# Transformer layer with stick-breaking and windowed attention and 32-expert routing

A Trainium2 kernel in raw Bass, and a series of changes to it. Each change is traced through the code, then its result is given.

The kernel runs one instruction stream per engine, and counting semaphores give every order between them. The attention part computes stick-breaking and windowed heads unit by unit: the tensor engine fills `bank`, and the vector and scalar engines turn scores into weights. A loop over eight token tiles then projects, adds the residual, normalizes, and routes each token to four of 32 experts. The expert part loops over `n_items` items of up to 256 rows: gpsimd gathers rows by index, the tensor engine runs the two expert layers, the scalar engine writes gated rows to `y_sb`, and gpsimd adds them into `acc_dram` by indexed scatters. A last loop adds the gated down bias, normalizes and stores the output.

## The inputs

The reference program's inputs, by name, type and shape:

~~~text
x: float32 [1, 1024, 1024]
attn_norm: float32 [1, 1024]
w_in: float32 [1, 1024, 2304]
b_in: float32 [1, 2304]
sb_out_norm: float32 [1, 512]
sw_out_norm: float32 [1, 512]
sinks: float32 [1, 8]
rel_bias_table: float32 [32, 8]
w_out: float32 [1, 1024, 1024]
b_out: float32 [1, 1024]
ffn_norm: float32 [1, 1024]
w_router: float32 [1, 1024, 32]
b_router: float32 [1, 32]
w_gate_up: float32 [1, 32, 1024, 2048]
b_gate_up: float32 [1, 32, 2048]
w_down: float32 [1, 32, 1024, 1024]
b_down: float32 [1, 32, 1024]
final_norm: float32 [1024]
~~~

## The kernel

This version passes the check below. Parts that the changes do not touch are left out, as marked.

~~~python
from contextlib import ExitStack
import numpy as np
import concourse.bass as bass
from concourse import mybir
ALU = mybir.AluOpType
ACT = mybir.ActivationFunctionType
AX = mybir.AxisListType
F32 = mybir.dt.float32
BF16 = mybir.dt.bfloat16
I32 = mybir.dt.int32
U32 = mybir.dt.uint32
P = 128
D = 1024
S = 1024
KT = D // P
NT = S // P
HD = 64
NH = 8
FF = 1024
FT = FF // P
NE = 32
TOPK = 4
ITEM = 256
MAX_ITEMS = NE + S * TOPK // ITEM
NEG = -1.0e30
EPS = 1e-5
N_BUCKETS, MAX_DISTANCE = 32, 128
SPAN = 2 * P
REL = 384
LIMIT, ALPHA = 7.0, 1.702
LN_EXP_TABLES = 6
QK_CHUNKS, V_CHUNKS = 13, 5
CHUNKS = QK_CHUNKS + V_CHUNKS
W_SLOTS = 8
GU_SLOTS, DN_SLOTS = FT, FT // 2
C_ID, C_CAUSAL, C_TRI, C_IOTA = 0, P, 2 * P, 3 * P
C_TOK_HI = C_IOTA + ITEM
C_TOK_LO = C_TOK_HI + NT
C_PAD_ROW = C_TOK_LO + NT
C_HALF = C_PAD_ROW + 2
C_ITEM_NO = C_HALF + 1
N_OVER = MAX_ITEMS - NE
C_CODE = C_ITEM_NO + N_OVER
CONST_COLS = C_CODE + 3 * NE
def program(nc, x, attn_norm, w_in, b_in, sb_out_norm, sw_out_norm, sinks, rel_bias_table, w_out, b_out,
# ... lines 46 to 51 left out
    h2_dram = nc.dram_tensor("h2_rows", [S, D], F32).ap()
    acc_dram = nc.dram_tensor("residual_rows", [S + ITEM, D], F32).ap()
    rel_dram = nc.dram_tensor("rel_rows", [P, NH, REL], F32).ap()
    with ExitStack() as ctx:
        base = 16512
        KB = 1024
        def at(name, shape, dtype, offset):
            return nc.alloc_sbuf_tensor_at(name, shape, dtype, offset=base + offset)
        def sem(name):
            return ctx.enter_context(nc.semaphore(name))
        cst = at("cst", [P, CONST_COLS], F32, 0)
        o = (CONST_COLS * 4 + 31) // 32 * 32
        def keep(name, shape, dtype):
            nonlocal o
            n = int(np.prod(shape[1:])) * (2 if dtype == BF16 else 4)
            t = at(name, shape, dtype, o)
            o += (n + 31) // 32 * 32
            return t
# ... lines 70 to 92 left out
        R, M, W, X, Y, Z, V = (18 * KB, 114 * KB, 146 * KB, 178 * KB, 186 * KB, 194 * KB, 202 * KB)
# ... lines 94 to 128 left out
        GT = at("GT", [NE, S], F32, Y + 4 * KB)
# ... lines 130 to 151 left out
        rb_bc = keep("rb_bc", [P, NE], F32)
        maskf = keep("maskf", [P, NE], F32)
        assert o <= 18 * KB, o
        bank = ctx.enter_context(nc.psum_tensor("bank", [P, 8, 512], F32))
        ident = cst[:, C_ID:C_ID + P]
        def col(k):
            return st[:, k:k + 1]
        d_const = sem("d_const")
# ... lines 160 to 165 left out
        d_relw = sem("d_relw")
        d_swb = sem("d_swb")
        d_mix = sem("d_mix")
        d_wo = sem("d_wo")
        d_x2 = [sem(f"d_x2{k}") for k in range(2)]
        d_bout = sem("d_bout")
        d_tail = sem("d_tail")
        d_h2 = sem("d_h2")
        d_acc = [sem(f"d_acc{k}") for k in range(2)]
        d_pad = sem("d_pad")
        d_gu = [sem(f"d_gu{k}") for k in range(GU_SLOTS)]
        d_dn = [sem(f"d_dn{k}") for k in range(DN_SLOTS)]
        d_gather = sem("d_gather")
        d_scatter = sem("d_scatter")
        d_final = sem("d_final")
        d_fin = [sem(f"d_fin{k}") for k in range(2)]
        d_out = [sem(f"d_out{k}") for k in range(2)]
        dve_step = sem("dve_step")
        act_step = sem("act_step")
# ... lines 185 to 188 left out
        proj_ready, proj_done = sem("proj_ready"), sem("proj_done")
        bias_ready = sem("bias_ready")
        z_ready, z_masked, ln_done = sem("z_ready"), sem("z_masked"), sem("ln_done")
        logw_ready, w_ready = sem("logw_ready"), sem("w_ready")
        wt_psum, wt_done, o_done = sem("wt_psum"), sem("wt_done"), sem("o_done")
        o_row_done, mix_ssq, mix_var, mix_rstd, mix_ready = (
            sem("o_row_done"), sem("mix_ssq"), sem("mix_var"), sem("mix_rstd"), sem("mix_ready"))
        es_in, es_done = sem("es_in"), sem("es_done")
        op_ready, xb_ready, x2_ready, x2_ssq, x2_var, x2_rstd = (
            sem("op_ready"), sem("xb_ready"), sem("x2_ready"), sem("x2_ssq"), sem("x2_var"), sem("x2_rstd"))
        h2_ready, h2T_psum, h2T_ready, lg_ready = (
# ... lines 200 to 213 left out
        NU = len(units)
        def unit_of(i, kind, h):
            return 16 * i + (8 if kind == "sw" else 0) + h
        def blocks(u):
            i, _, kind = units[u]
            return i + 1 if kind == "sb" else min(i + 1, 2)
# ... lines 220 to 232 left out
        def z(u):
            n = blocks(u)
            if n > 4:
                return bank[:, z_bank[u]:z_bank[u] + 2, :].rearrange("p a b -> p (a b)")[:, 0:n * P]
            return bank[:, z_bank[u], 0:n * P]
        groups, first_group = [], {}
        def add_groups(key, n):
            first_group[key] = len(groups)
            for b in range(0, n, 4):
                groups.append((key, b, min(4, n - b)))
# ... lines 243 to 253 left out
        def groups_through(key):
            n = blocks(key) if isinstance(key, int) else 4
            return first_group[key] + (n + 3) // 4
        def sb_no(u):
            return 8 * units[u][0] + units[u][1] + 1
        block = ctx.enter_context(nc.Block())
        @block.sync
        def _(sp):
# ... lines 262 to 317 left out
            def load_gu(e, j):
                for half in range(2):
                    c0 = FF * half + P * j
                    sp.dma_start(gu_w[:, j, :, half, :], w_gate_up[e, :, c0:c0 + P]
                                 .rearrange("(k p) f -> p k f", p=P)).then_inc(d_gu[j], 16)
            def load_dn(e, j):
                sp.dma_start(dn_w[:, j], w_down[e, 2 * P * j:2 * P * j + 2 * P, :]
                             .rearrange("(k p) d -> p k d", p=P)).then_inc(d_dn[j], 16)
# ... lines 326 to 329 left out
            for t in range(NT):
                if t >= 2:
                    sp.wait_ge(d_acc[t % 2], 16 * (t // 2))
                    sp.wait_ge(h2_ready, t - 1)
                sp.dma_start(x2[:, t % 2], x[t * P:(t + 1) * P, :]).then_inc(d_x2[t % 2], 16)
                if t >= 1:
                    sp.wait_ge(x2_ready, t)
                    sp.dma_start(acc_dram[(t - 1) * P:t * P, :], x2[:, (t - 1) % 2]).then_inc(d_acc[(t - 1) % 2], 16)
                    sp.wait_ge(h2_ready, t)
                    sp.dma_start(h2_dram[(t - 1) * P:t * P, :], h2[:]).then_inc(d_h2, 16)
                load_gu(0, t)
            sp.wait_ge(x2_ready, NT)
            sp.dma_start(bdown[:], b_down).then_inc(d_tail, 16)
            sp.dma_start(acc_dram[(NT - 1) * P:NT * P, :], x2[:, (NT - 1) % 2]).then_inc(d_acc[(NT - 1) % 2], 16)
            sp.wait_ge(h2_ready, NT)
            sp.dma_start(h2_dram[(NT - 1) * P:NT * P, :], h2[:]).then_inc(d_h2, 16)
# ... lines 346 to 349 left out
            def refill(i, e):
                for j in range(GU_SLOTS):
                    sp.wait_ge(gu_ready, FT * i + (j + 1 - FT))
                    load_gu(e, j)
                for j in range(DN_SLOTS):
                    sp.wait_ge(dn_used, DN_SLOTS * i + (j + 1 - DN_SLOTS))
                    load_dn(e, j)
            with sp.Fori(1, NE) as i:
                refill(i, i)
            sp.wait_ge(tables_ready, 1)
            n_items = sp.value_load(item_tab[0:1, 2 * MAX_ITEMS:2 * MAX_ITEMS + 1], min_val=NE, max_val=MAX_ITEMS - 1)
            with sp.If(n_items > NE):
                with sp.Fori(NE, n_items) as i:
                    e = sp.value_load(item_tab[0:1, bass.ds(i, 1)], min_val=0, max_val=NE - 1)
                    refill(i, e)
            sp.wait_ge(d_scatter, 32 * n_items)
            for t in range(NT):
                if t >= 2:
                    sp.wait_ge(d_out[t % 2], 16 * (t // 2))
                sp.dma_start(fin[:, t % 2], acc_dram[t * P:(t + 1) * P, :]).then_inc(d_fin[t % 2], 16)
                if t >= 1:
                    sp.wait_ge(fin_ready, t)
                    sp.dma_start(out[(t - 1) * P:t * P, :], fin[:, (t - 1) % 2]).then_inc(d_out[(t - 1) % 2], 16)
            sp.wait_ge(fin_ready, NT)
            sp.dma_start(out[(NT - 1) * P:NT * P, :], fin[:, (NT - 1) % 2]).then_inc(d_out[(NT - 1) % 2], 16)
# ... lines 375 to 377 left out
        def _(pool):
            pool.wait_ge(d_const, 16)
            def rstd(ready, n, done, dst, src):
                pool.wait_ge(ready, n)
                pool.tensor_tensor(dst, src, cst[:, C_HALF:C_HALF + 1], ALU.pow).then_inc(done, 1)
            for t in range(NT):
                rstd(var_done, t + 1, rstd_done, col(16 + t), col(8 + t))
            pool.wait_ge(d_swb, 16)
            pool.wait_ge(rstd_done, NT)
            pool.memset(swbias[0:64, :, 192:256], NEG).then_inc(bias_ready, 1)
            pool.wait_ge(bias_ready, 1)
            pool.memset(swbias[64:128, :, 0:64], NEG).then_inc(bias_ready, 1)
            pool.wait_ge(bias_ready, 2)
            for n in range(2 * NT):
                rstd(mix_var, n + 1, mix_rstd, col(40 + n), col(24 + n))
            pool.wait_ge(d_bout, 32)
            for t in range(NT):
                pool.wait_ge(d_x2[t % 2], 16 * (t // 2 + 1))
                pool.tensor_tensor(x2[:, t % 2], x2[:, t % 2], bout_bc[:], ALU.add).then_inc(xb_ready, 1)
                rstd(x2_var, t + 1, x2_rstd, col(64 + t), col(56 + t))
            pool.wait_ge(op_ready, NT)
            pool.memset(y_sb[:], 0.0).then_inc(cur_ready, 1)
            pool.wait_ge(cur_ready, 1)
            for k in range(2):
                pool.dma_start(acc_dram[S + k * P:S + (k + 1) * P, :], y_sb[:, k]).then_inc(d_pad, 16)
            pool.wait_ge(d_pad, 32)
            pool.wait_ge(d_h2, 16 * NT)
            for k in range(2):
                pool.wait_ge(d_acc[k], 16 * (NT // 2))
            pool.wait_ge(tables_ready, 1)
            def gather():
                for k in range(2):
                    pool.indirect_dma_start(xg[:, k], None, h2_dram,
                                            bass.IndirectOffsetOnAxis(ap=gather_idx[:, k:k + 1].bitcast(U32), axis=0)
                                            ).then_inc(d_gather, 16)
            pool.wait_ge(slots_ready, 1)
            gather()
            n_items = pool.value_load(item_tab[0:1, 2 * MAX_ITEMS:2 * MAX_ITEMS + 1], min_val=NE, max_val=MAX_ITEMS - 1)
            with pool.Fori(0, n_items) as i:
                pool.wait_ge(slots_ready, i + 2)
                pool.wait_ge(xgT_psum, 4 * i + 4)
                pool.sem_inc(pool_passed, 1)
                gather()
                pool.wait_ge(y_ready, 2 * i + 2)
                pool.sem_inc(pool_passed, 1)
                for k in range(2):
                    pool.indirect_dma_start(acc_dram, bass.IndirectOffsetOnAxis(
                        ap=scat_idx[:, k:k + 1].bitcast(U32), axis=0), y_sb[:, k], None,
                        compute_op=ALU.add).then_inc(d_scatter, 16)
                pool.wait_ge(d_scatter, 32 * i + 32)
            for t in range(NT):
                rstd(fin_var, t + 1, fin_rstd, col(64 + t), col(56 + t))
            pool.wait_ge(d_gather, 32 * n_items + 32)
        @block.tensor
        def _(pe):
            pe.wait_ge(d_const, 16)
            pe.wait_ge(d_rel, 32)
            pe.matmul(bank[0:NH, 7, 0:REL], rel_tab[:], onehot[:], start=True, stop=True).then_inc(setup_pe, 1)
            pe.wait_ge(d_rows, 16 * 18)
# ... lines 437 to 472 left out
            def scores(u):
# ... lines 474 to 476 left out
                if prev[u] >= 0:
                    pe.wait_ge(logw_ready, prev[u] + 1)
                if kind == "sb":
                    q_tile, k_tile, r0, k0 = h // 2, 4 + h // 2, HD * (h % 2), 0
# ... lines 481 to 488 left out
            def turn(key):
                n = blocks(key) if isinstance(key, int) else 4
                if isinstance(key, int):
                    pe.wait_ge(w_ready, key + 1)
                    i, h, kind = units[key]
                    src = tB[:, (sb_no(key) - 1) % 2, :] if kind == "sb" else tC[:, h % 4, :]
# ... lines 495 to 527 left out
                        turn(key)
                if u >= 1:
                    values(u - 1)
            for key in tail_mix:
                turn(key)
            pe.wait_ge(d_wo, 32)
            pe.wait_ge(wt_done, len(groups))
            def project(t):
                if t >= 2:
                    pe.wait_ge(x2_ssq, t - 1)
                for half in range(2):
                    for k in range(KT):
                        mm = pe.matmul(bank[:, 2 * (t % 2) + half, :], mixT[:, k, P * t:P * t + P],
                                       wo_sb[:, k, 512 * half:512 * half + 512], start=(k == 0), stop=(k == KT - 1))
                mm.then_inc(op_ready, 1)
            def router(t):
                pe.wait_ge(h2_ready, t + 1)
                if t == 0:
                    pe.wait_ge(d_vb, 80)
# ... lines 547 to 556 left out
                for k in range(KT):
                    mm = pe.matmul(bank[:, 6, 0:NE], h2T[:, k, :], wrt[:, k, :], start=(k == 0), stop=(k == KT - 1))
                mm.then_inc(lg_ready, 1)
            def ranks(t):
                pe.wait_ge(gates_ready, t + 1)
                if t >= 1:
                    pe.wait_ge(pos_ready, t)
                for s in range(t):
                    pe.matmul(bank[:, 7, 0:NE], ones_b[:], mask_b[:, s, :], start=(s == 0), stop=False)
                pe.matmul(bank[:, 7, 0:NE], tri_b[:], mask_b[:, t, :], start=(t == 0), stop=True)
                pe.transpose(bank[0:NE, 7, P:2 * P], gates[:, t, :], ident).then_inc(rank_ready, 1)
# ... lines 568 to 578 left out
            def slots(n, e):
                pe.wait_ge(sel_ready, n + 1)
                for k in range(2):
                    for t in range(NT):
                        mm = pe.matmul(bank[:, 7, 8 * k:8 * k + 6], sel[:, t, P * k:P * k + P],
                                       route[:, t, bass.ds(e, 1), :].rearrange("p a b -> p (a b)"),
                                       start=(t == 0), stop=(t == NT - 1))
                mm.then_inc(slots_psum, 1)
            def turn_rows(n):
                pe.wait_ge(d_gather, 32 * n + 32)
                for b in range(4):
                    for kk in range(2):
                        for a in range(2):
                            k = 2 * b + kk
                            mm = pe.transpose(bank[:, b, ITEM * kk + P * a:ITEM * kk + P * a + P],
                                              xg[:, a, P * k:P * k + P], ident)
                    mm.then_inc(xgT_psum, 1)
            def hidden(i, n):
                for j in range(FT):
                    pe.wait_ge(d_gu[j], 32 * i + 32)
                    if j >= 4:
                        pe.wait_ge(act_ready, FT * i + (j - 3))
                    for half in range(2):
                        for k in range(KT):
                            mm = pe.matmul(bank[:, j % 4, ITEM * half:ITEM * half + n], gu_w[:, j, k, half, :],
                                           xgT[:, k, 0:n], start=(k == 0), stop=(k == KT - 1))
                    mm.then_inc(gu_ready, 1)
                    if j == 4:
                        pe.wait_ge(y_ready, 2 * i)
                        slots_next()
            def down(i, tiles):
                for j in range(FT):
                    pe.wait_ge(act_ready, FT * i + j + 1)
                    if j % 2 == 0:
                        pe.wait_ge(d_dn[j // 2], 16 * i + 16)
                    for a in range(tiles):
                        for half in range(2):
                            mm = pe.matmul(bank[:, 4 + 2 * a + half, :], actT[:, j, P * a:P * a + P],
                                           dn_w[:, j // 2, j % 2, 512 * half:512 * half + 512],
                                           start=(j == 0), stop=(j == FT - 1))
                    if j % 2:
                        mm.then_inc(dn_used, 1)
            pe.wait_ge(tables_ready, 1)
            n_items = pe.value_load(item_tab[0:1, 2 * MAX_ITEMS:2 * MAX_ITEMS + 1], min_val=NE, max_val=MAX_ITEMS - 1)
            slots(0, 0)
            turn_rows(0)
            with pe.Fori(0, n_items) as i:
                e_next = pe.value_load(item_tab[0:1, bass.ds(i + 1, 1)], min_val=0, max_val=NE - 1)
                n_tok = pe.value_load(item_tab[0:1, bass.ds(i + MAX_ITEMS, 1)], min_val=0, max_val=ITEM)
                pe.wait_ge(xgT_ready, 4 * i + 4)
                def slots_next():
                    slots(i + 1, e_next)
# ... lines 631 to 641 left out
                turn_rows(i + 1)
                pe.wait_ge(slots_ready, i + 2)
                with pe.If(n_tok > 128):
                    down(i, 2)
                with pe.Else():
                    down(i, 1)
            pe.wait_ge(d_tail, 32)
            for t in range(NT):
                if t == 0:
                    pe.wait_ge(y_ready, 2 * n_items)
                if t >= 2:
                    pe.wait_ge(fin_sum, t - 1)
                for half in range(2):
                    mm = pe.matmul(bank[:, 4 + 2 * (t % 2) + half, :], GT[:, P * t:P * t + P],
                                   bdown[:, 512 * half:512 * half + 512], start=True, stop=True)
                mm.then_inc(fb_ready, 1)
        @block.scalar
        def _(act):
            steps = [0]
            def chain(ins):
                steps[0] += 1
                ins.then_inc(act_step, 1)
                act.wait_ge(act_step, steps[0])
# ... lines 665 to 667 left out
            def square(t):
                act.wait_ge(d_x[t % 3], 16 * (t // 3 + 1))
                chain(act.activation(junk[:], xt[:, t % 3], ACT.Square, accum_out=col(t)))
                act.sem_inc(ssq_done, 1)
            square(0)
            for t in range(NT):
# ... lines 674 to 680 left out
            def softplus_tail(u):
                b = sb_no(u) - 1
                a = tA[:, b % 2, 0:blocks(u) * P]
                act.wait_ge(z_masked, b + 1)
                if b >= 2:
                    act.wait_ge(logw_ready, unit_of((b - 2) // 8, "sb", (b - 2) % 8) + 1)
                chain(act.activation(a, z(u), ACT.Abs))
                chain(act.activation(a, a, ACT.Exp, scale=-1.0))
                act.activation(a, a, ACT.Ln, bias=1.0).then_inc(ln_done, 1)
            def weights(u):
                i, h, kind = units[u]
                act.wait_ge(logw_ready, u + 1)
                if kind == "sb":
                    a = tB[:, (sb_no(u) - 1) % 2, 0:blocks(u) * P]
                    act.activation(a, a, ACT.Exp).then_inc(w_ready, 1)
                else:
                    a = tC[:, h % 4, 0:blocks(u) * P]
                    chain(act.activation(a, a, ACT.Exp, bias=neg_max[:, i % 2, h:h + 1],
                                         accum_out=row_sum[:, i % 2, h:h + 1]))
                    act.sem_inc(w_ready, 1)
            def mix_square(i, part):
                n = 2 * i + part
                act.wait_ge(o_row_done, n + 1)
                chain(act.activation(junk[:, 0:512], o_row[:, part], ACT.Square, accum_out=col(24 + n)))
                act.sem_inc(mix_ssq, 1)
            def sink_term(i):
                act.wait_ge(es_in, i + 1)
                act.activation(sw_den[:, 1], sw_den[:, 0], ACT.Exp).then_inc(es_done, 1)
            for u in range(NU + 1):
                if u < NU and units[u][2] == "sb":
                    softplus_tail(u)
                if u >= 1:
                    weights(u - 1)
                    i, h, kind = units[u - 1]
                    if kind == "sw" and h == 3:
                        mix_square(i, 0)
                    if kind == "sw" and h == 7:
                        sink_term(i)
                    if kind == "sb" and h == 3 and i >= 1:
                        mix_square(i - 1, 1)
            mix_square(NT - 1, 1)
            def x2_square(t):
                act.wait_ge(x2_ready, t + 1)
                chain(act.activation(bank[:, 2 * (t % 2):2 * (t % 2) + 2, :], x2[:, t % 2].rearrange("p (h d) -> p h d", h=2),
                                     ACT.Square, accum_out=col(t)))
                act.sem_inc(x2_ssq, 1)
            def h2_turned(t):
                for g in range(2):
                    act.wait_ge(h2T_psum, 2 * t + g + 1)
                    act.copy(h2T[:, 4 * g:4 * g + 4, :], bank[:, 4 + g, :].rearrange("p (k t) -> p k t", k=4)
                             ).then_inc(h2T_ready, 1)
            def soft_gates(t):
                act.wait_ge(ex_in, t + 1)
                act.activation(exl[:], lg[:], ACT.Exp, bias=col(80)).then_inc(ex_done, 1)
            x2_square(0)
            for t in range(NT):
                if t + 1 < NT:
                    x2_square(t + 1)
                h2_turned(t)
                soft_gates(t)
            act.wait_ge(tables_ready, 1)
            n_items = act.value_load(item_tab[0:1, 2 * MAX_ITEMS:2 * MAX_ITEMS + 1], min_val=NE, max_val=MAX_ITEMS - 1)
            act.wait_ge(d_pad, 32)
            def gated_rows(i):
                act.wait_ge(dn_used, DN_SLOTS * i + DN_SLOTS)
                act.wait_ge(cur_ready, i + 2)
                act.wait_ge(d_scatter, 32 * i)
                for a in range(2):
                    act.activation(y_sb[:, a].rearrange("p (h d) -> p h d", h=2), bank[:, 4 + 2 * a:6 + 2 * a, :],
                                   ACT.Copy, scale=gate_cur[:, a:a + 1]).then_inc(y_ready, 1)
            with act.Fori(0, n_items) as i:
                for j in range(FT):
                    act.wait_ge(gate_ready, FT * i + j + 1)
                    act.activation(s_t[:, j % 2], g_t[:, j % 2], ACT.Sigmoid, scale=ALPHA).then_inc(sig_ready, 1)
                gated_rows(i)
            for t in range(NT):
                act.wait_ge(fin_sum, t + 1)
                act.activation(xg[:, 0], fin[:, t % 2], ACT.Square, accum_out=col(t)).then_inc(act_step, 1)
                steps[0] += 1
                act.wait_ge(act_step, steps[0])
                act.sem_inc(fin_ssq, 1)
        @block.vector
        def _(dve):
            steps = [0]
            def chain(ins):
                steps[0] += 1
                ins.then_inc(dve_step, 1)
                dve.wait_ge(dve_step, steps[0])
# ... lines 769 to 779 left out
            def variance(ssq, n, width, dst, src, done):
                dve.wait_ge(ssq, n)
                dve.tensor_scalar(dst, src, 1.0 / width, EPS, ALU.mult, ALU.add).then_inc(done, 1)
            dve.wait_ge(d_attn, 16)
            variance(ssq_done, 1, D, col(8), col(0), var_done)
# ... lines 785 to 793 left out
            for c in range(CHUNKS):
                for half in range(2):
# ... lines 796 to 798 left out
                    if c < QK_CHUNKS:
                        query = c < 4 or 8 <= c < 12
                        dve.tensor_scalar(qkT[:, c, 512 * half:512 * half + 512], src, qk_bias[:, c:c + 1],
                                          HD ** -0.5 if query else 1.0, ALU.add, ALU.mult).then_inc(proj_done, 1)
                    else:
                        f0 = P * (c - QK_CHUNKS)
# ... lines 805 to 808 left out
            def mask_scores(u):
                i = units[u][0]
                dve.wait_ge(z_ready, u + 1)
                d = z(u)[:, i * P:i * P + P]
                dve.tensor_tensor(d, d, cst[:, C_CAUSAL:C_CAUSAL + P], ALU.add).then_inc(z_masked, 1)
            def stick(u):
                b = sb_no(u) - 1
                n = blocks(u) * P
                ta, tb = tA[:, b % 2, 0:n], tB[:, b % 2, 0:n]
                dve.wait_ge(ln_done, b + 1)
                if b >= 2:
                    dve.wait_ge(wt_psum, groups_through(unit_of((b - 2) // 8, "sb", (b - 2) % 8)))
                chain(dve.scalar_tensor_tensor(tb, z(u), 0.0, ta, ALU.max, ALU.add))
                chain(dve.tensor_tensor_scan(ta[:, ::-1], tb[:, ::-1], tb[:, ::-1], 0.0, ALU.add, ALU.max))
                dve.tensor_tensor(tb, z(u), ta, ALU.subtract).then_inc(logw_ready, 1)
            def window(u):
                i, h, _ = units[u]
                n = blocks(u) * P
                tc = tC[:, h % 4, 0:n]
                dve.wait_ge(z_ready, u + 1)
                if i == 0 and h == 0:
                    dve.wait_ge(bias_ready, 2)
                if u >= 16 or h >= 4:
                    before = u - 4 if h >= 4 else u - 12
                    dve.wait_ge(wt_psum, groups_through(before))
                chain(dve.tensor_tensor(tc, z(u), swbias[:, h, SPAN - n:SPAN], ALU.add))
                m = neg_max[:, i % 2, h:h + 1]
                chain(dve.tensor_reduce(m, tc, AX.X, ALU.max))
                dve.tensor_scalar(m, m, sinks_bc[:, h:h + 1], -1.0, ALU.max, ALU.mult).then_inc(logw_ready, 1)
            def empty(key):
                n = blocks(key) if isinstance(key, int) else 4
# ... lines 840 to 850 left out
                            dve.wait_ge(o_done, before + 1)
                        dst = wT[:, (sb_no(key) - 1) % 2, b:b + w, :] if kind == "sb" else tD[:, h % 2, 0:w, :]
                    dve.tensor_copy(dst, src).then_inc(wt_done, 1)
            def sb_rows(i):
                dve.wait_ge(o_done, unit_of(i, "sb", 7) + 1)
                if i >= 1:
                    dve.wait_ge(wt_psum, groups_through(("mix", i - 1, 0)))
                dve.tensor_copy(o_row[:, 0], bank[:, 6, :]).then_inc(o_row_done, 1)
            def sw_sinks(i):
                dve.wait_ge(logw_ready, unit_of(i, "sw", 7) + 1)
                dve.tensor_tensor(sw_den[:, 0], sinks_bc[:], neg_max[:, i % 2], ALU.add).then_inc(es_in, 1)
            def sw_rows(i):
                dve.wait_ge(es_done, i + 1)
                dve.wait_ge(w_ready, unit_of(i, "sw", 7) + 1)
                chain(dve.tensor_tensor(sw_den[:, 2], sw_den[:, 1], row_sum[:, i % 2], ALU.add))
                chain(dve.reciprocal(sw_den[:, 3], sw_den[:, 2]))
                dve.wait_ge(o_done, unit_of(i, "sw", 7) + 1)
                if i >= 1:
                    dve.wait_ge(wt_psum, groups_through(("mix", i - 1, 1)))
                dve.tensor_tensor(o_row[:, 1].rearrange("p (h d) -> p h d", h=NH),
                                  bank[:, 7, :].rearrange("p (h d) -> p h d", h=NH),
                                  sw_den[:, 3].unsqueeze(2).to_broadcast([P, NH, HD]), ALU.mult
                                  ).then_inc(o_row_done, 1)
            def mix_variance(i, part):
                n = 2 * i + part
                variance(mix_ssq, n + 1, 512, col(24 + n), col(24 + n), mix_var)
            def mix_rows(i, part):
                n = 2 * i + part
                dve.wait_ge(mix_rstd, n + 1)
                if n == 0:
                    dve.wait_ge(d_mix, 32)
                dve.scalar_tensor_tensor(o_row[:, part], o_row[:, part], col(40 + n), mix_bc[:, part],
                                         ALU.mult, ALU.mult).then_inc(mix_ready, 1)
            mask_scores(0)
            for u in range(NU + 1):
# ... lines 886 to 914 left out
            def residual(t):
                dve.wait_ge(op_ready, t + 1)
                dve.wait_ge(xb_ready, t + 1)
                rows = x2[:, t % 2].rearrange("p (h d) -> p h d", h=2)
                dve.tensor_tensor(rows, bank[:, 2 * (t % 2):2 * (t % 2) + 2, :], rows, ALU.add).then_inc(x2_ready, 1)
            def normed(t):
                variance(x2_ssq, t + 1, D, col(56 + t), col(t), x2_var)
                dve.wait_ge(x2_rstd, t + 1)
                if t >= 1:
                    dve.wait_ge(d_h2, 16 * t)
                    dve.wait_ge(h2T_psum, 2 * t)
                dve.scalar_tensor_tensor(h2[:], x2[:, t % 2], col(64 + t), ffn_bc[:], ALU.mult, ALU.mult
                                         ).then_inc(h2_ready, 1)
            def routing(t):
                if t >= 1:
                    dve.wait_ge(ex_done, t)
                dve.wait_ge(lg_ready, t + 1)
                chain(dve.tensor_tensor(lg[:], bank[:, 6, 0:NE], rb_bc[:], ALU.add))
                chain(dve.max(top8[:], lg[:]))
                dve.tensor_scalar(col(80), top8[:, 0:1], -1.0, None, ALU.mult).then_inc(ex_in, 1)
                v4 = top8[:, TOPK - 1:TOPK]
                chain(dve.tensor_scalar(gtm[:], lg[:], v4, None, ALU.is_gt))
                chain(dve.tensor_reduce(col(81), gtm[:], AX.X, ALU.add))
                chain(dve.tensor_scalar(col(82), col(81), -1.0, float(TOPK), ALU.mult, ALU.add))
                chain(dve.tensor_scalar(eqm[:], lg[:], v4, None, ALU.is_equal))
                chain(dve.tensor_tensor_scan(rk[:], eqm[:], eqm[:], 0.0, ALU.add, ALU.max))
                chain(dve.scalar_tensor_tensor(eqm[:], rk[:], col(82), eqm[:], ALU.is_le, ALU.mult))
                chain(dve.tensor_tensor(maskf[:], gtm[:], eqm[:], ALU.add))
                dve.tensor_copy(mask_b[:, t, :], maskf[:])
                dve.wait_ge(ex_done, t + 1)
                g = gates[:, t, :]
                chain(dve.tensor_tensor(g, exl[:], maskf[:], ALU.mult))
                chain(dve.tensor_reduce(col(83), g, AX.X, ALU.add))
                chain(dve.reciprocal(col(84), col(83)))
                chain(dve.tensor_scalar(g, g, col(84), None, ALU.mult))
                dve.sem_inc(gates_ready, 1)
                part = [route[:, t, :, 3 + k] for k in range(3)]
                chain(dve.tensor_copy(part[0], g))
                chain(dve.tensor_tensor(rk[:], g, part[0], ALU.subtract))
                chain(dve.tensor_copy(part[1], rk[:]))
                chain(dve.tensor_tensor(rk[:], rk[:], part[1], ALU.subtract))
                chain(dve.tensor_copy(part[2], rk[:]))
                dve.tensor_scalar(route[:, t, :, 0], maskf[:], 0.0, cst[:, C_TOK_HI + t:C_TOK_HI + t + 1], ALU.mult, ALU.add)
                dve.tensor_scalar(route[:, t, :, 1], maskf[:], 0.0, cst[:, C_TOK_LO + t:C_TOK_LO + t + 1], ALU.mult, ALU.add)
                chain(dve.memset(route[:, t, :, 2], 1.0))
            def places(t):
                dve.wait_ge(rank_ready, t + 1)
                chain(dve.scalar_tensor_tensor(pos[:, t, :], bank[:, 7, 0:NE], 1.0, mask_b[:, t, :], ALU.add, ALU.mult))
                chain(dve.tensor_scalar(pos[:, t, :], pos[:, t, :], -1.0, None, ALU.add))
                dve.tensor_copy(GT[:, P * t:P * t + P], bank[0:NE, 7, P:2 * P]).then_inc(pos_ready, 1)
            residual(0)
            normed(0)
            for t in range(NT):
                if t + 1 < NT:
                    residual(t + 1)
                    if t + 1 < NT:
                        normed(t + 1)
                routing(t)
                if t >= 1:
                    places(t - 1)
            places(NT - 1)
            dve.wait_ge(rank_ready, NT + 1)
            chain(dve.tensor_copy(cnt[:], bank[:, 6, 0:NE]))
            for c in range(3):
                dve.tensor_scalar(flags[:, c, :], cnt[:], float(ITEM * (c + 1)), None, ALU.is_gt)
            dve.memset(item_base[:], 0.0)
            dve.memset(item_tab[:], 0)
            chain(dve.tensor_scalar(over2[:, 0, 0:NE], cnt[:], float(ITEM), None, ALU.min))
            fl = flags[:].rearrange("p c e -> p (c e)")
            chain(dve.tensor_tensor_scan(prefix[:], fl, fl, 0.0, ALU.add, ALU.max))
# ... lines 985 to 988 left out
            chain(dve.tensor_tensor(over[:], prefix[:].unsqueeze(1).to_broadcast(wide),
                                    cst[:, C_ITEM_NO:C_ITEM_NO + N_OVER].unsqueeze(2).to_broadcast(wide), ALU.is_equal))
            chain(dve.tensor_tensor(over[:], over[:], fl.unsqueeze(1).to_broadcast(wide), ALU.mult))
            chain(dve.tensor_tensor(over2[:], over[:], cst[:, C_CODE:C_CODE + 3 * NE].unsqueeze(1).to_broadcast(wide), ALU.mult))
            chain(dve.tensor_reduce(st[:, 0:N_OVER], over2[:], AX.X, ALU.add))
            for c in range(3):
                chain(dve.tensor_tensor(over2[:, :, c * NE:(c + 1) * NE], over[:, :, c * NE:(c + 1) * NE],
                                        cnt[:].unsqueeze(1).to_broadcast([P, N_OVER, NE]), ALU.mult))
            chain(dve.tensor_reduce(st[:, 32:32 + N_OVER], over2[:], AX.X, ALU.add))
            chain(dve.tensor_reduce(st[:, 48:48 + N_OVER], over[:], AX.X, ALU.add))
# ... lines 999 to 1011 left out
            def select(base_col, e):
                for t in range(NT):
                    ins = dve.tensor_scalar(sel[:, t, :], iota, base_col, pos[:, t, bass.ds(e, 1)] if e is not None else pos[:, t, 0:1],
                                            ALU.add, ALU.is_equal)
                ins.then_inc(sel_ready, 1)
# ... lines 1017 to 1030 left out
            def take_rows(n):
                for b in range(4):
                    dve.wait_ge(xgT_psum, 4 * n + (b + 1))
                    dve.tensor_copy(xgT[:, 2 * b:2 * b + 2, :], bank[:, b, :].rearrange("p (k t) -> p k t", k=2)
                                    ).then_inc(xgT_ready, 1)
# ... lines 1036 to 1039 left out
            OWN = 2 * FT + 2 + 10
            start = steps[0]
            with dve.Fori(0, n_items) as i:
# ... lines 1043 to 1045 left out
                def own(ins):
                    done[0] += 1
                    ins.then_inc(dve_step, 1)
                    dve.wait_ge(dve_step, OWN * i + (start + done[0]))
                def clamp(j):
                    dve.wait_ge(gu_ready, FT * i + j + 1)
                    b = bank[:, j % 4, :]
                    dve.tensor_scalar(g_t[:, j % 2], b[:, 0:ITEM], gu_bias[:, bass.ds(e * 16 + j, 1)], LIMIT,
                                      ALU.add, ALU.min).then_inc(gate_ready, 1)
                    own(dve.tensor_scalar(u_t[:, j % 2], b[:, ITEM:2 * ITEM], up_bias1[:, bass.ds(e * 8 + j, 1)],
                                          LIMIT + 1, ALU.add, ALU.min))
                    own(dve.scalar_tensor_tensor(p_t[:, j % 2], u_t[:, j % 2], 1.0 - LIMIT, g_t[:, j % 2],
                                                 ALU.max, ALU.mult))
                def hidden_out(j):
                    dve.wait_ge(sig_ready, FT * i + j + 1)
                    dve.tensor_tensor(actT[:, j, :], p_t[:, j % 2], s_t[:, j % 2], ALU.mult).then_inc(act_ready, 1)
                for j in range(FT):
                    clamp(j)
                    if j >= 1:
                        hidden_out(j - 1)
                    if j == 1:
                        dve.wait_ge(y_ready, 2 * i)
                        dve.wait_ge(d_scatter, 32 * i)
                        own(dve.tensor_copy(gate_cur[:], gate_next[:]))
                        own(dve.tensor_copy(scat_idx[:], scat_next[:]))
                        dve.sem_inc(cur_ready, 1)
                    if j == 2:
                        dve.wait_ge(slots_psum, i + 1)
                        select(item_base[:, bass.ds(i + 1, 1)], e_next)
                    if j == 5:
                        dve.wait_ge(d_gather, 32 * i + 32)
                        read_slots(i + 1, own)
# ... lines 1078 to 1080 left out
            for t in range(NT):
# ... lines 1082 to 1084 left out
                dve.tensor_tensor(rows, bank[:, 4 + 2 * (t % 2):6 + 2 * (t % 2), :], rows, ALU.add).then_inc(fin_sum, 1)
                variance(fin_ssq, t + 1, D, col(56 + t), col(t), fin_var)
                dve.wait_ge(fin_rstd, t + 1)
                dve.scalar_tensor_tensor(fin[:, t % 2], fin[:, t % 2], col(64 + t), final_bc[:], ALU.mult, ALU.mult
                                         ).then_inc(fin_ready, 1)
def shape_constants():
# ... lines 1091 to 1104 left out
def relative_buckets():
    half, exact = N_BUCKETS // 2, N_BUCKETS // 4
    rel = np.arange(REL) - (2 * P - 1)
    n = np.abs(rel)
    ratio = np.log(np.maximum(n, 1).astype(np.float32) / np.float32(exact)) / np.float32(np.log(MAX_DISTANCE / exact))
    large = np.minimum(exact + (ratio * np.float32(half - exact)).astype(np.int32), half - 1)
    bucket = np.where(rel > 0, half, 0) + np.where(n < exact, n, large)
    return (bucket[None, :] == np.arange(N_BUCKETS)[:, None]).astype(np.float32)
_INS = ["x", "attn_norm", "w_in", "b_in", "sb_out_norm", "sw_out_norm", "sinks", "rel_bias_table", "w_out", "b_out",
        "ffn_norm", "w_router", "b_router", "w_gate_up", "b_gate_up", "w_down", "b_down", "final_norm"]
def kernel(**inputs):
    import concourse.bacc as bacc
    from concourse.bass_utils import run_bass_kernel_spmd
    nc = bacc.Bacc("TRN2", target_bir_lowering=False, num_devices=1)
    arrays = {f"in_{n}": np.ascontiguousarray(inputs[n]) for n in _INS}
    arrays["in_constants"] = shape_constants()
    arrays["in_bucket_onehot"] = relative_buckets()
    args = [nc.dram_tensor(n, a.shape, mybir.dt.from_np(a.dtype), kind="ExternalInput").ap() for n, a in arrays.items()]
    args.append(nc.dram_tensor("out_0", (1, S, D), F32, kind="ExternalOutput").ap())
    program(nc, *args)
    r = run_bass_kernel_spmd(nc, [arrays], core_ids=[0])
    return r.results[0]["out_0"]
~~~

## The check

Each version is built for the chip and then run in the instruction-level simulator with its race detector on. The run must end, and the outputs must be finite and agree with the reference within bounds. A version can fail by a data race (a PSUM bank conflict among them), a semaphore race, a deadlock, NaN or inf, wrong values, a read of memory that it has not written, or a refusal by the build. The simulator fills memory that was never written with NaN and refuses most reads of bytes that still belong to an earlier tile.

## Change 1, to the kernel above

~~~diff
--- before.py
+++ after.py
@@ -721,8 +721,7 @@
             mix_square(NT - 1, 1)
             def x2_square(t):
                 act.wait_ge(x2_ready, t + 1)
-                chain(act.activation(bank[:, 2 * (t % 2):2 * (t % 2) + 2, :], x2[:, t % 2].rearrange("p (h d) -> p h d", h=2),
-                                     ACT.Square, accum_out=col(t)))
+                chain(act.activation(h2T[:].rearrange("p k t -> p (k t)"), x2[:, t % 2], ACT.Square, accum_out=col(t)))
                 act.sem_inc(x2_ssq, 1)
             def h2_turned(t):
                 for g in range(2):
~~~

The change sends the elementwise output of the squaring in `x2_square` to `h2T` instead of to two banks of `bank`. Two things are to be checked: whether the bytes of `h2T` have no other reader or writer left when `x2_square(0)` writes them, and whether `router(t - 1)` has finished reading `h2T` before `x2_square(t + 1)` writes it.

`x2_square(0)` waits for `x2_ready` 1, which `residual(0)` raises after `op_ready` 1. `project(0)` stands behind `pe.wait_ge(wt_done, len(groups))`, so every transposed attention block has been copied out and the attention buffers are finished. The tile loop's own operands, `mixT`, `wo_sb` and `x2`, are used again later: `project(4)` waits for `x2_ssq` 3, and `x2_square(2)` stands after `h2_turned(0)`. The kernel above already fills `h2T` while these are live, so they occupy other bytes.

On the scalar engine `x2_square(t + 1)` follows `soft_gates(t - 1)`, which waits for `ex_in` t. `routing(t - 1)` raises it after `lg_ready` t, attached to the last matmul of `router(t - 1)`. All eight reads of `h2T` are over by then.

`chain` holds the engine until the squares are written. `h2_turned(t)` then overwrites all eight blocks, four per `g`, and each copy raises `h2T_ready` by 1 when it has written its four. Only `accum_out=col(t)` is used further, so no square reaches the router.

Verdict: it passes the check.

Result: the version passed the check.

## Change 2, to the kernel above

~~~diff
--- before.py
+++ after.py
@@ -172,7 +172,6 @@
         d_tail = sem("d_tail")
         d_h2 = sem("d_h2")
         d_acc = [sem(f"d_acc{k}") for k in range(2)]
-        d_pad = sem("d_pad")
         d_gu = [sem(f"d_gu{k}") for k in range(GU_SLOTS)]
         d_dn = [sem(f"d_dn{k}") for k in range(DN_SLOTS)]
         d_gather = sem("d_gather")
@@ -362,7 +361,7 @@
                 with sp.Fori(NE, n_items) as i:
                     e = sp.value_load(item_tab[0:1, bass.ds(i, 1)], min_val=0, max_val=NE - 1)
                     refill(i, e)
-            sp.wait_ge(d_scatter, 32 * n_items)
+            sp.wait_ge(d_scatter, 32 * n_items + 32)
             for t in range(NT):
                 if t >= 2:
                     sp.wait_ge(d_out[t % 2], 16 * (t // 2))
@@ -396,11 +395,12 @@
                 pool.tensor_tensor(x2[:, t % 2], x2[:, t % 2], bout_bc[:], ALU.add).then_inc(xb_ready, 1)
                 rstd(x2_var, t + 1, x2_rstd, col(64 + t), col(56 + t))
             pool.wait_ge(op_ready, NT)
-            pool.memset(y_sb[:], 0.0).then_inc(cur_ready, 1)
-            pool.wait_ge(cur_ready, 1)
             for k in range(2):
-                pool.dma_start(acc_dram[S + k * P:S + (k + 1) * P, :], y_sb[:, k]).then_inc(d_pad, 16)
-            pool.wait_ge(d_pad, 32)
+                pool.memset(y_sb[:, k], 0.0).then_inc(y_ready, 1)
+            pool.wait_ge(y_ready, 2)
+            for k in range(2):
+                pool.dma_start(acc_dram[S + k * P:S + (k + 1) * P, :], y_sb[:, k]).then_inc(d_scatter, 16)
+            pool.wait_ge(d_scatter, 32)
             pool.wait_ge(d_h2, 16 * NT)
             for k in range(2):
                 pool.wait_ge(d_acc[k], 16 * (NT // 2))
@@ -418,13 +418,13 @@
                 pool.wait_ge(xgT_psum, 4 * i + 4)
                 pool.sem_inc(pool_passed, 1)
                 gather()
-                pool.wait_ge(y_ready, 2 * i + 2)
+                pool.wait_ge(y_ready, 2 * i + 4)
                 pool.sem_inc(pool_passed, 1)
                 for k in range(2):
                     pool.indirect_dma_start(acc_dram, bass.IndirectOffsetOnAxis(
                         ap=scat_idx[:, k:k + 1].bitcast(U32), axis=0), y_sb[:, k], None,
                         compute_op=ALU.add).then_inc(d_scatter, 16)
-                pool.wait_ge(d_scatter, 32 * i + 32)
+                pool.wait_ge(d_scatter, 32 * i + 64)
             for t in range(NT):
                 rstd(fin_var, t + 1, fin_rstd, col(64 + t), col(56 + t))
             pool.wait_ge(d_gather, 32 * n_items + 32)
@@ -604,7 +604,7 @@
                                            xgT[:, k, 0:n], start=(k == 0), stop=(k == KT - 1))
                     mm.then_inc(gu_ready, 1)
                     if j == 4:
-                        pe.wait_ge(y_ready, 2 * i)
+                        pe.wait_ge(y_ready, 2 * i + 2)
                         slots_next()
             def down(i, tiles):
                 for j in range(FT):
@@ -648,7 +648,7 @@
             pe.wait_ge(d_tail, 32)
             for t in range(NT):
                 if t == 0:
-                    pe.wait_ge(y_ready, 2 * n_items)
+                    pe.wait_ge(y_ready, 2 * n_items + 2)
                 if t >= 2:
                     pe.wait_ge(fin_sum, t - 1)
                 for half in range(2):
@@ -740,11 +740,10 @@
                 soft_gates(t)
             act.wait_ge(tables_ready, 1)
             n_items = act.value_load(item_tab[0:1, 2 * MAX_ITEMS:2 * MAX_ITEMS + 1], min_val=NE, max_val=MAX_ITEMS - 1)
-            act.wait_ge(d_pad, 32)
             def gated_rows(i):
                 act.wait_ge(dn_used, DN_SLOTS * i + DN_SLOTS)
-                act.wait_ge(cur_ready, i + 2)
-                act.wait_ge(d_scatter, 32 * i)
+                act.wait_ge(cur_ready, i + 1)
+                act.wait_ge(d_scatter, 32 * i + 32)
                 for a in range(2):
                     act.activation(y_sb[:, a].rearrange("p (h d) -> p h d", h=2), bank[:, 4 + 2 * a:6 + 2 * a, :],
                                    ACT.Copy, scale=gate_cur[:, a:a + 1]).then_inc(y_ready, 1)
@@ -1064,8 +1063,8 @@
                     if j >= 1:
                         hidden_out(j - 1)
                     if j == 1:
-                        dve.wait_ge(y_ready, 2 * i)
-                        dve.wait_ge(d_scatter, 32 * i)
+                        dve.wait_ge(y_ready, 2 * i + 2)
+                        dve.wait_ge(d_scatter, 32 * i + 32)
                         own(dve.tensor_copy(gate_cur[:], gate_next[:]))
                         own(dve.tensor_copy(scat_idx[:], scat_next[:]))
                         dve.sem_inc(cur_ready, 1)
~~~

The change drops `d_pad`, counts the zeroing and storing of the pad rows on `y_ready` and `d_scatter`, and adjusts thresholds on those semaphores and `cur_ready`. Two things are to be checked: whether every wait on `y_ready`, `d_scatter` and `cur_ready` matches its new starting count, and whether `gated_rows(0)` writes `y_sb` only after both pad stores have read it.

`y_ready` starts at 2, one per `memset` of a half of `y_sb`, and each `gated_rows` adds 2. Before item i's rows it stands at 2i + 2, after them at 2i + 4, and at the end at `2 * n_items + 2`; the waits use these counts. `d_scatter` starts at 32 from two stores and gains 32 per item: 32i + 32 before item i, 32i + 64 after it, `32 * n_items + 32` at the end. `cur_ready` loses the old memset's increment, so the `sem_inc` at `j == 1` takes it to i + 1, which `gated_rows` now asks.

`gated_rows(0)` waits for `d_scatter` 32. Item 0's scatters cannot supply any of it, since they follow `y_ready` 4, which needs both activations of `gated_rows(0)`. The 32 is therefore two full stores, and the Trainium skill ("DMA: Bandwidth & Descriptors") states that the full count means all data landed.

The stores follow `pool.wait_ge(y_ready, 2)`, and neither they nor the memsets wait for any item, so no circle forms.

Verdict: it passes the check.

Result: the version passed the check.

## Change 3, on top of change 2

~~~diff
--- before.py
+++ after.py
@@ -172,6 +172,7 @@
         d_tail = sem("d_tail")
         d_h2 = sem("d_h2")
         d_acc = [sem(f"d_acc{k}") for k in range(2)]
+        d_pad = sem("d_pad")
         d_gu = [sem(f"d_gu{k}") for k in range(GU_SLOTS)]
         d_dn = [sem(f"d_dn{k}") for k in range(DN_SLOTS)]
         d_gather = sem("d_gather")
@@ -361,7 +362,7 @@
                 with sp.Fori(NE, n_items) as i:
                     e = sp.value_load(item_tab[0:1, bass.ds(i, 1)], min_val=0, max_val=NE - 1)
                     refill(i, e)
-            sp.wait_ge(d_scatter, 32 * n_items + 32)
+            sp.wait_ge(d_scatter, 32 * n_items)
             for t in range(NT):
                 if t >= 2:
                     sp.wait_ge(d_out[t % 2], 16 * (t // 2))
@@ -604,7 +605,7 @@
                                            xgT[:, k, 0:n], start=(k == 0), stop=(k == KT - 1))
                     mm.then_inc(gu_ready, 1)
                     if j == 4:
-                        pe.wait_ge(y_ready, 2 * i + 2)
+                        pe.wait_ge(y_ready, 2 * i)
                         slots_next()
             def down(i, tiles):
                 for j in range(FT):
@@ -648,7 +649,7 @@
             pe.wait_ge(d_tail, 32)
             for t in range(NT):
                 if t == 0:
-                    pe.wait_ge(y_ready, 2 * n_items + 2)
+                    pe.wait_ge(y_ready, 2 * n_items)
                 if t >= 2:
                     pe.wait_ge(fin_sum, t - 1)
                 for half in range(2):
@@ -1063,8 +1064,8 @@
                     if j >= 1:
                         hidden_out(j - 1)
                     if j == 1:
-                        dve.wait_ge(y_ready, 2 * i + 2)
-                        dve.wait_ge(d_scatter, 32 * i + 32)
+                        dve.wait_ge(y_ready, 2 * i)
+                        dve.wait_ge(d_scatter, 32 * i)
                         own(dve.tensor_copy(gate_cur[:], gate_next[:]))
                         own(dve.tensor_copy(scat_idx[:], scat_next[:]))
                         dve.sem_inc(cur_ready, 1)
~~~

The change declares `d_pad` again and lowers the `y_ready` and `d_scatter` thresholds by one item in the sync, tensor and vector streams. Two things are to be checked: whether the last item's scatters have landed in `acc_dram` before the loads into `fin` read it, and whether the previous item's scatters have finished with `scat_idx` before the vector engine overwrites it.

`d_scatter` holds 32 after the pad stores and 32 * n_items + 32 after the last item. The sync engine now goes on at `32 * n_items`, which is reached one item earlier. The last two scatters can then be outstanding while the loads into `fin` read `acc_dram`, so this order is lost. The loads still wait until the scatters of all items but the last have landed, and `min_val=NE` declares `n_items` to be at least 32.

`scat_idx` breaks sooner. At item 1 and `j == 1` the vector engine waits for `y_ready` 2 and `d_scatter` 32. The two memsets and the two pad stores supply both counts. Item 0's scatters, which take their row numbers from `scat_idx`, are what raises `d_scatter` from 32 to 64.

The earlier wait on `sig_ready` 9 in `hidden_out(0)` places `gated_rows(0)` before this point, but the scatters come after `gated_rows(0)`. So `own(dve.tensor_copy(scat_idx[:], scat_next[:]))` overwrites item 0's row numbers with nothing holding it until the scatters have read them.

Verdict: it fails with a data race.

Result: the version failed with a data race.

~~~text
RaceCondition: Single-core race (core 0)
WRITE(scat_idx_71) without proper synchronization with prior op READ(scat_idx_71) that updates d_scatter to 48, but this WRITE only waited on d_scatter >= 32.
Prior Instruction I-784 :  PL DMACopy out=[dt.float32@residual_rows_set:[[1024, 1280], [1, 1024]]] in=[dt.float32@y_sb_87_set:[[2048, 128], [1, 1024]], dt.uint32@scat_idx_71_set:[[2, 128], [1, 1]], R[Pool_last_index_782]] queue=qPoolDynamic mode=Copy oob_is_err=True cce_op=AluOpType.add single_packet=False ant_dge_precooked=False  update:S[d_scatter]+=16
Current Instruction I-8284 : DVE TensorCopy wait:S[dve_step]>=R[DVE_tmp_8281] out=[dt.int32@scat_idx_71_set:[[2, 128], [1, 2]]] in=[dt.int32@scat_next_70_set:[[2, 128], [1, 2]]]  update:S[dve_step]++1
~~~

## Change 4, on top of change 2

~~~diff
--- before.py
+++ after.py
@@ -424,7 +424,7 @@
                     pool.indirect_dma_start(acc_dram, bass.IndirectOffsetOnAxis(
                         ap=scat_idx[:, k:k + 1].bitcast(U32), axis=0), y_sb[:, k], None,
                         compute_op=ALU.add).then_inc(d_scatter, 16)
-                pool.wait_ge(d_scatter, 32 * i + 64)
+                pool.wait_ge(d_scatter, 32 * i + 32)
             for t in range(NT):
                 rstd(fin_var, t + 1, fin_rstd, col(64 + t), col(56 + t))
             pool.wait_ge(d_gather, 32 * n_items + 32)
@@ -604,7 +604,7 @@
                                            xgT[:, k, 0:n], start=(k == 0), stop=(k == KT - 1))
                     mm.then_inc(gu_ready, 1)
                     if j == 4:
-                        pe.wait_ge(y_ready, 2 * i + 2)
+                        pe.wait_ge(y_ready, 2 * i)
                         slots_next()
             def down(i, tiles):
                 for j in range(FT):
~~~

The change lowers by one item the `d_scatter` wait that closes the gpsimd loop and the `y_ready` wait before `slots_next()`. Two things are to be checked: whether one item's scatters into `acc_dram` have landed before the next item's are issued, and whether `gated_rows(i - 1)` has finished reading `bank` 7 before `slots(i + 1, e_next)` writes there.

Item i's scatters are issued after `pool.wait_ge(y_ready, 2 * i + 4)`. The memsets give 2 of that count and `gated_rows` of items 0 to i give 2 each, so both activations of `gated_rows(i)` are done. Those waited for `d_scatter` 32i + 32: 32 from the pad stores and 32 from each of items 0 to i − 1, with nothing later issued. The scatters of item i − 1 have landed in full, although the loop's closing wait is now met as soon as it is reached. The sync engine still waits for `32 * n_items + 32`.

`gated_rows(i - 1)` reads banks 6 and 7 for `a` = 1, and `slots(i + 1, e_next)` writes bank 7. Its `pe.wait_ge(sel_ready, n + 1)` asks for i + 2. `slots(0, 0)` uses the first count before the loop, and `select` at `j == 2` adds one per item, so item i supplies count i + 2.

At `j == 1` of item i the vector engine has already waited for `y_ready` 2i + 2, which includes `gated_rows(i - 1)`. Bank 7 is free.

Verdict: it passes the check.

Result: the version passed the check.

## Change 5, on top of change 2

~~~diff
--- before.py
+++ after.py
@@ -418,7 +418,7 @@
                 pool.wait_ge(xgT_psum, 4 * i + 4)
                 pool.sem_inc(pool_passed, 1)
                 gather()
-                pool.wait_ge(y_ready, 2 * i + 4)
+                pool.wait_ge(y_ready, 2 * i + 2)
                 pool.sem_inc(pool_passed, 1)
                 for k in range(2):
                     pool.indirect_dma_start(acc_dram, bass.IndirectOffsetOnAxis(
~~~

The change lowers the gpsimd engine's `y_ready` wait before the scatters from `2 * i + 4` to `2 * i + 2`. Two things are to be checked: whether both activations of `gated_rows(i)` have written `y_sb` before the scatters of item `i` read it, and whether `scat_idx` holds the rows of item `i` when those scatters are issued.

`y_ready` gets 2 from the two memsets and 2 from each `gated_rows`, so 2i + 2 is complete when `gated_rows(i - 1)` ends. At item 0 the memsets alone satisfy the wait. gpsimd then issues item 0's scatters, which read `y_sb` without any count from `gated_rows(0)`.

On the scalar engine `gated_rows(0)` waits for `dn_used` 4, `cur_ready` 1 and `d_scatter` 32. The two pad stores supply the whole 32. The first scatter of item 0 reads `y_sb[:, 0]` and adds its 16 only on top of that. The activation for `a` = 0 therefore writes `y_sb[:, 0]` with nothing making it wait for that read, and nothing makes the scatter wait for the activation.

For `scat_idx`, the vector engine copies at `j == 1` and then raises `cur_ready` to i + 1, which `gated_rows(i)` awaits. A `y_ready` count of 2i + 4 carried that copy to gpsimd; 2i + 2 carries item i − 1's, and whether the loop's `slots_ready` wait carries item i's rests on lines left out. Whatever `scat_idx` holds, the scatters and the activation race on `y_sb`, and item i's rows can receive old contents.

Verdict: it fails with a data race.

Result: the version failed with a data race.

~~~text
RaceCondition: Single-core race (core 0)
WRITE(y_sb_87) without proper synchronization with prior op READ(y_sb_87) that updates d_scatter to 48, but this WRITE only waited on d_scatter >= 32. The prior op is SDMA packets on SWDGE queue 0 (qPoolDynamic) engines 0,1,2,3,4,5,6,7,8,9,10,11,12,13,14,15 (#6 on engine 0).
Prior Instruction I-786 :  PL DMACopy out=[dt.float32@residual_rows_set:[[1024, 1280], [1, 1024]]] in=[dt.float32@y_sb_87_set:[[2048, 128], [1, 1024]], dt.uint32@scat_idx_71_set:[[2, 128], [1, 1]], R[Pool_last_index_784]] queue=qPoolDynamic mode=Copy oob_is_err=True cce_op=AluOpType.add single_packet=False ant_dge_precooked=False  update:S[d_scatter]+=16
[cut]
~~~
